# A change to a kernel

A Trainium2 kernel in Tile. Each change is traced through the code before it is run; then its result is given, and at the end why.

## The inputs

From the reference program:

~~~python
D_MODEL = 2048
BATCH = 1
SEQ = 256
DEPTH = 2
HEAD_DIM = 64
RWKV_HEADS = 16
NSA_HEADS = 16
D_RWKV = RWKV_HEADS * HEAD_DIM
D_NSA = NSA_HEADS * HEAD_DIM
D_MIX = D_RWKV + D_NSA
DECAY_LORA = 96
AAA_LORA = 96
MV_LORA = 64
GATE_LORA = 256
GN_EPS = 64e-5
NSA_KV_HEADS = 4
NSA_KV = NSA_KV_HEADS * HEAD_DIM
CMP_BLOCK = 32
CMP_STRIDE = 16
CMP_HIDDEN = 256
SEL_BLOCK = 64
N_SELECT = 8
WINDOW = 512
Q_BLOCK = 128
ROPE_THETA = 10000.0
NEG = -1e30
FORCE = 1e4
D_FF = 4 * D_MODEL
LN_EPS = 1e-5
DN_ALPHA = (2 * DEPTH) ** 0.25
DN_BETA = (8 * DEPTH) ** -0.25
RWKV_COLS = 3 * D_RWKV + DECAY_LORA + AAA_LORA + GATE_LORA
NSA_COLS = D_NSA + 6 * NSA_KV + 3 * NSA_HEADS
IN_COLS = RWKV_COLS + NSA_COLS
kernel_name = "hymba_rwkv7_nsa_deepnorm_adaln"
_drawn_inputs = setup_inputs
def setup_inputs(seed: int = 0) -> dict:
    key = jax.random.key(seed)
    keys = iter(jax.random.split(key, 40))
    nrm = lambda shape, s: jax.random.normal(next(keys), shape, jnp.float32) * s
    unif = lambda shape, lo, hi: jax.random.uniform(next(keys), shape, jnp.float32, lo, hi)
    L, D = DEPTH, D_MODEL
    return {
        "x": nrm((BATCH, SEQ, D), 1.0),
        "c": nrm((BATCH, D), 1.0),
        "w_ada": nrm((L, D, 6 * D), 0.2 * D ** -0.5),
        "b_ada": nrm((L, 6 * D), 0.02),
        "w_in": nrm((L, D, IN_COLS), D ** -0.5),
        "rwkv_mu": unif((L, RWKV_COLS), 0.0, 1.0),
        "rwkv_w0": unif((L, D_RWKV), -6.5, -1.5),
        "rwkv_w2": nrm((L, DECAY_LORA, D_RWKV), 0.5 * DECAY_LORA ** -0.5),
        "rwkv_a0": nrm((L, D_RWKV), 0.1),
        "rwkv_a2": nrm((L, AAA_LORA, D_RWKV), 0.5 * AAA_LORA ** -0.5),
        "rwkv_g2": nrm((L, GATE_LORA, D_RWKV), GATE_LORA ** -0.5),
        "rwkv_k_k": 0.85 + nrm((L, D_RWKV), 0.05),
        "rwkv_k_a": 1.0 + nrm((L, D_RWKV), 0.05),
        "rwkv_r_k": nrm((L, RWKV_HEADS, HEAD_DIM), 0.1),
        "rwkv_lnx_g": 1.0 + nrm((L, D_RWKV), 0.05),
        "rwkv_lnx_b": nrm((L, D_RWKV), 0.02),
        "rwkv_v0": nrm((L - 1, D_RWKV), 0.1),
        "rwkv_v1": nrm((L - 1, D_RWKV, MV_LORA), D_RWKV ** -0.5),
        "rwkv_v2": nrm((L - 1, MV_LORA, D_RWKV), 0.5 * MV_LORA ** -0.5),
        "nsa_cmp_pos": nrm((L, 2, CMP_BLOCK, HEAD_DIM), 0.1),
        "nsa_cmp_w1": nrm((L, 2, CMP_BLOCK * HEAD_DIM, CMP_HIDDEN), (CMP_BLOCK * HEAD_DIM) ** -0.5),
        "nsa_cmp_w2": nrm((L, 2, CMP_HIDDEN, HEAD_DIM), CMP_HIDDEN ** -0.5),
        "w_out": nrm((L, D_MIX, D), DN_BETA * D_MIX ** -0.5),
        "ln1_g": 1.0 + nrm((L, D), 0.05),
        "ln1_b": nrm((L, D), 0.02),
        "mlp_w1": nrm((L, D, D_FF), D ** -0.5),
        "mlp_w2": nrm((L, D_FF, D), DN_BETA * D_FF ** -0.5),
        "ln2_g": 1.0 + nrm((L, D), 0.05),
        "ln2_b": nrm((L, D), 0.02),
    }
def setup_inputs(seed=0):
    import zlib
    import numpy as np
    out = dict(_drawn_inputs(seed))
    spreads = {}
    factors = {'rwkv_w2': 8.0,
     'rwkv_a0': 6.341,
     'rwkv_k_k': 6.233,
     'rwkv_k_a': 5.112,
     'rwkv_lnx_g': 5.844,
     'rwkv_lnx_b': 8.0,
     'rwkv_v0': 8.0,
     'nsa_cmp_pos': 5.565}
    for name, (base, spread) in spreads.items():
        noise = np.random.default_rng([zlib.crc32(name.encode()), seed]).standard_normal(out[name].shape)
        drawn = base * np.exp(spread * noise) if base else spread * noise
        out[name] = __import__('jax').numpy.asarray(drawn.astype(out[name].dtype))
    for name, factor in factors.items():
        out[name] = (out[name] * factor).astype(out[name].dtype)
    return out
~~~

## The kernel

This version passes the check below. Parts that the changes do not touch are left out, as marked.

~~~python
import math
from contextlib import ExitStack, nullcontext
import numpy as np
import concourse.bacc as bacc
import concourse.bass as bass
import concourse.tile as tile
from concourse import mybir
from concourse.bass_utils import run_bass_kernel_spmd
FT = mybir.dt.float32
FR = mybir.dt.float32r
I32 = mybir.dt.int32
AF = mybir.ActivationFunctionType
OP = mybir.AluOpType
PSUM = bass.MemoryType.PSUM
D, T, NL, FF = 2048, 256, 2, 8192
ALPHA = float((2 * NL) ** 0.25)
LN_EPS, GN_EPS = 1e-5, 64e-5
NEG = -1e30
NC_CMP = 15
NS = 20
G1 = 7
LAM = -0.5 * math.exp(-0.5)
KORD = [0, 1, 2, 3, 8, 9, 10, 11, 12, 13, 14, 15, 4, 5, 6, 7]
PAIRS = [(4 * (2 * (j // 4)) + j % 4, 4 * (2 * (j // 4) + 1) + j % 4) for j in range(8)]
VOFF, _o = {}, 0
for _n, _w in (("bada", 96), ("mu", 28), ("w0", 8), ("a0", 8), ("kk", 8), ("ka", 8), ("rk", 8), ("lg", 8), ("lb", 8),
               ("v0", 8), ("l1g", 16), ("l1b", 16), ("l2g", 16), ("l2b", 16)):
    VOFF[_n] = (_o, _w)
    _o += _w
NV = _o
# ... lines 31 to 36 left out
NCST = _o
def constants():
    f = np.float32
    c = np.zeros((128, NCST), f)
    def put(n, v):
        o, w = COFF[n]
        c[:, o:o + w] = v
# ... lines 44 to 57 left out
    put("cos", np.tile(np.cos(ang).T, (4, 1)))
    put("sin", np.tile(np.sin(ang).T, (4, 1)))
# ... lines 60 to 72 left out
    put("o2048", f(1.0 / 2048))
    return c
def lay_out(a):
    f = np.float32
# ... lines 77 to 85 left out
    RW, NB = 3520, 3520 + 1024
# ... lines 87 to 90 left out
    order += list(range(2048, 3072))
    rk = lambda p: list(range(p * 128, p * 128 + 128)) + list(range(1024 + p * 128, 1024 + p * 128 + 128))
    order += [i for p in range(4) for i in rk(p)]
    for i in (0, 1, 2, 4):
        order += list(range(NB + i * 256, NB + i * 256 + 256))
    order += [i for p in range(4, 8) for i in rk(p)]
    order += list(range(NB + 768, NB + 1024)) + list(range(NB + 1280, NB + 1536))
    for j in range(8):
        for h in PAIRS[j]:
            order += list(range(RW + h * 64, RW + h * 64 + 64))
    order = np.array(order)
    assert len(order) == 6144
    w = np.concatenate([a["w_in"], np.zeros((NL, D, 1), f)], 2)[:, :, order]
    def normal(w):
        l, k, n = w.shape
        return w.reshape(l, k // 1024, 8, 128, n // 128, 128).transpose(0, 4, 1, 3, 2, 5).reshape(l, -1, 128, 1024)
    def kout(w, g):
        l, k, n = w.shape
        return w.reshape(l, k // (128 * g), g, 128, n).transpose(0, 1, 3, 2, 4).reshape(l, -1, 128, g * n)
    w0 = w[:1, :, :NS * 128].reshape(1, 8, 2, 128, NS // 4, 2, 256).transpose(0, 1, 4, 3, 5, 2, 6).reshape(1, -1, 128, 1024)
    win = [np.concatenate([w0, normal(w[:1, :, NS * 128:4608])], 1),
# ... lines 112 to 115 left out
    w = a["w_out"][:, np.array(rows)].reshape(NL, 16, 128, D)[:, KORD].reshape(NL, D, D)
    out["wout"] = np.concatenate([np.concatenate([normal(w[:1, :, :1024]), kout(w[1:, :, :1024], 1)], 0), normal(w[..., 1024:])], 1)
    w = a["mlp_w1"]
    out["w1"] = np.concatenate([kout(w[..., :1024], 1), normal(w[..., 1024:])], 1)
    w = a["mlp_w2"]
    out["w2"] = np.concatenate([normal(w[:, g * 2048:(g + 1) * 2048]) for g in range(4)], 1)
    ch = lambda v: v.reshape(NL, -1, 128).transpose(0, 2, 1)
    vec = np.zeros((NL, 128, NV), f)
    def put(n, v, l=slice(None)):
        o, wd = VOFF[n]
        vec[l, :, o:o + wd] = v
    put("bada", ch(a["b_ada"]))
    rcols = np.concatenate([order[:2560], order[3584:4608]])
    mu = np.concatenate([a["rwkv_mu"], np.zeros((NL, 6128 - 3520 + 1), f)], 1)[:, rcols]
    put("mu", ch(mu))
    for n, s in (("w0", "w0"), ("a0", "a0"), ("kk", "k_k"), ("ka", "k_a"), ("rk", "r_k"), ("lg", "lnx_g"), ("lb", "lnx_b")):
        put(n, ch(a["rwkv_" + s].reshape(NL, -1)))
    put("v0", a["rwkv_v0"].reshape(8, 128).T, 1)
    for n, s in (("l1g", "ln1_g"), ("l1b", "ln1_b"), ("l2g", "ln2_g"), ("l2b", "ln2_b")):
        put(n, ch(a[s]))
    out["vec"] = vec
    out["cst"] = constants()
    wa2 = np.stack([a["rwkv_w2"].reshape(NL, 96, 8, 128), a["rwkv_a2"].reshape(NL, 96, 8, 128)], 3)
    out["wa2"] = np.ascontiguousarray(wa2.transpose(0, 2, 1, 3, 4)).reshape(NL, 8, 96, 256)
    out["g2"] = np.ascontiguousarray(a["rwkv_g2"].reshape(NL, 2, 128, 8, 128).transpose(0, 3, 2, 1, 4)).reshape(NL, 8, 128, 256)
    out["v1"] = np.ascontiguousarray(a["rwkv_v1"].reshape(8, 128, 64).transpose(1, 0, 2)).reshape(128, 512)
    out["v2"] = np.ascontiguousarray(a["rwkv_v2"].reshape(64, 1024))
    out["cw1"] = np.ascontiguousarray(a["nsa_cmp_w1"].reshape(NL, 2, 4, 4, 128, 256).transpose(0, 1, 2, 4, 3, 5)).reshape(NL, 2, 4, 128, 1024)
    out["cw2"] = np.ascontiguousarray(a["nsa_cmp_w2"].reshape(NL, 2, 2, 128, 64).transpose(0, 3, 1, 2, 4)).reshape(NL, 128, 256)
    pos = a["nsa_cmp_pos"].reshape(NL, 2, 16, 2, 64).transpose(0, 4, 1, 3, 2).reshape(NL, 64, 64)
    out["pos"] = np.concatenate([pos, pos], 1)
    return {k: np.ascontiguousarray(v, dtype=f) for k, v in out.items()}
def tile_trunk(tc, ap, outT, dbg=None):
    nc = tc.nc
    V, A, G, PE, SY = nc.vector, nc.scalar, nc.gpsimd, nc.tensor, nc.sync
    with ExitStack() as ctx:
        sb = ctx.enter_context(tc.tile_pool(name="sb", bufs=1))
        psp = ctx.enter_context(tc.tile_pool(name="psp", bufs=1, space=PSUM))
        drp = ctx.enter_context(tc.tile_pool(name="drp", bufs=1, space=bass.MemoryType.DRAM))
        BUFS = {"S": 52, "OG": 4, "wf": 5, "wh": 4, "wl": 4, "UR": 8, "TM": 8, "BK": 8, "SV": 2, "QB": 2, "ZV": 2, "Us": 2, "rk": 4, "sh": 2,
                "loa": 1, "loc": 1, "sm": 1, "pc": 2, "tya": 6, "tyc": 6, "tyn": 8,}
        def st(tag, shape, dt=FT, name=None):
            if dbg is not None:
                dbg.setdefault("_sz", {})
                dbg["_sz"][tag] = max(dbg["_sz"].get(tag, 0), int(np.prod(shape[1:])) * 4 * BUFS.get(tag, 1))
            return sb.tile(shape, dt, name=name or tag, tag=tag, bufs=BUFS.get(tag, 1))
        def slab(dt=FT, name="slab"):
            return st("S", [128, T], dt, name)
        def mx(th, shape, name="mx"):
            return psp.tile(shape, FT, name=name, tag="mx" + th, bufs=1 if th in "mn" else 2)
        def accb(shape, name="acc", tag="acc"):
            return psp.tile(shape, FT, name=name, tag=tag, bufs=2)
        def tiny(th, n, dt=FT):
            return st("ty" + th, [128, n], dt)
        cst = st("cst", [128, NCST])
        SY.dma_start(cst, ap["cst"])
        cs = lambda n: cst[:, COFF[n][0]:COFF[n][0] + COFF[n][1]]
        ident = cs("ident")
        Dt = st("Dt", [128, 32, 32])
        G.memset(Dt, 0.0)
        ax_d = drp.tile([128, 16, T], FT, name="ax_d")
        v_d = [drp.tile([128, 8, T], FT, name=f"v_d{l}") for l in range(NL)]
        def mm(o, l, r, start=True, stop=True):
            return PE.matmul(o, l, r, start=start, stop=stop, skip_group_check=True)
        def dump(name, t):
            if dbg and name in dbg:
                SY.dma_start(dbg[name], t)
        def split(hi_src, lo_src=None):
            hi, lo = slab(FR, "hi"), slab(FR, "lo")
            A.copy(hi, hi_src)
            V.tensor_sub(lo, lo_src if lo_src is not None else hi_src, hi.bitcast(FT))
            return hi, lo
        def unit(src):
            wf = st("wf", [128, 1024])
            SY.dma_start(wf, src)
            out = []
            for i in range(2):
                wh, wl = st("wh", [128, 512], FR), st("wl", [128, 512], FR)
                s = slice(i * 512, i * 512 + 512)
                with tc.high_priority(1000000):
                    A.copy(wh, wf[:, s])
                    V.tensor_sub(wl, wf[:, s], wh.bitcast(FT))
                out.append((wh, wl))
            def part(o, n=128):
                s = slice(o % 512, o % 512 + n)
                return out[o // 512][0][:, s], out[o // 512][1][:, s]
            return part
        def mm3(o, w, x, first, last):
            (wh, wl), (xh, xl) = w, x
            mm(o, wh, xh, first, False)
            mm(o, wl, xh, False, False)
            mm(o, wh, xl, False, last)
        fill, done, count = [None], [0], [0]
        def block(src, u0, xs, evict, rot=False, prio=500000):
            bank = accb([128, 2, T])
            acc = bank[:, 0]
            for u in range(2):
                w = unit(src[u0 + u])
                for k in range(8):
                    mm3(acc, w(k * 128), xs[u * 8 + k], u + k == 0, u * 8 + k == 15)
                if fill[0]:
                    fill[0](1)
                count[0] += 1
            with tc.high_priority(prio):
                evict(acc, bank[:, 1]) if rot else evict(acc)
        def kouter(src, u0, xs, evict):
            accs = [accb([128, 2, T], tag=t) for t in ("acc", "acc", "mxc", "mxc")]
            for kt in range(16):
                w = unit(src[u0 + kt])
                for b in range(8):
                    mm3(accs[b // 2][:, b % 2], w(b * 128), xs[kt], kt == 0 and b % 2 == 0, kt == 15)
            with tc.high_priority(500000):
                for b in range(8):
                    evict(b, accs[b // 2][:, b % 2])
        def start(src, hs, ahead, sums):
            lead = (x for g in range(1, 8) for x in ahead(g))
            n, steps, off = 0, 0, 1
            for g in range(8):
                for j, s in enumerate(sums):
                    if j % 2 == 0:
                        w = unit(src[g * len(sums) // 2 + j // 2])
                    bank = accb([128, 2, T], tag=("acc", "mxc", "mxa")[j % 3])
                    for k in range(2):
                        for i in range(2):
                            mm3(bank[:, i], w(j % 2 * 512 + k * 256 + i * 128), hs[2 * g + k], k + i == 0, k == 1)
                            n += 1
                            while steps < off + n // len(sums):
                                next(lead, None)
                                steps += 1
# ... lines 245 to 247 left out
                        else:
                            V.tensor_add(s, s, bank)
        def rsqrt(y, v, t):
            V.tensor_scalar(y.bitcast(I32), v.bitcast(I32), -0.5, 1597463007.0, op0=OP.mult, op1=OP.add)
            for _ in range(3):
                V.tensor_mul(t, y, y)
                V.scalar_tensor_tensor(t, t, -0.5, v, op0=OP.mult, op1=OP.mult)
                V.scalar_tensor_tensor(y, t, 1.5, y, op0=OP.add, op1=OP.mult)
        def head_rsqrt(th, sq, ind, floor):
            tp = mx(th, [128, 2, 2], "tp")
            for i in range(2):
                mm(tp[:, i], sq[:, i * 128:i * 128 + 128], ind)
            v, y, t = tiny(th, 4), tiny(th, 4), tiny(th, 4)
            V.tensor_scalar(v, tp.rearrange("p a b -> p (a b)"), floor, None, op0=OP.max)
            rsqrt(y, v, t)
            ex = st("ex" + th, [128, 4, 64])
            V.tensor_copy(ex, y[:, :, None].to_broadcast([128, 4, 64]))
            b = mx(th, [128, T], "rb")
            for i in range(2):
                PE.transpose(b[:, i * 128:i * 128 + 128], ex[:, 2 * i:2 * i + 2].rearrange("p a b -> p (a b)"), ident)
            return b
        vecs, mods, modh = [], [], st("modh", [128, 96])
        for l in range(NL):
            v = st(f"vec{l}", [128, NV])
            SY.dma_start(v, ap["vec"][l])
            vecs.append(v)
            mods.append((st(f"mod{l}", [128, 96]), modh))
        def vc(l, n, i=None, w=1):
            o, wd = VOFF[n]
            return vecs[l][:, o:o + wd] if i is None else vecs[l][:, o + i:o + i + w]
        def cond_half(h, after):
            cb, th = st("SV", [128, 1024], name="cond"), st("QB", [128, 1024], name="condt")
            src = ap["c"]
            SY.dma_start(cb, bass.AP(tensor=src.tensor, offset=src.offset + h * 1024, ap=[[0, 128], [1, 1024]]))
            A.activation(th, cb, AF.Tanh, scale=0.5)
            with tc.issue_after(after):
                V.scalar_tensor_tensor(cb, th, 1.0, cb, op0=OP.add, op1=OP.mult)
            return cb
        gate = [None]
        def ada(l, b, h, cb):
            wa = st("QB", [128, 1024], name="wa")
            SY.dma_start(wa, ap["wada"][l, b, :, h * 1024:h * 1024 + 1024])
            mod, half = mods[l]
            init = vc(l, "bada", b) if h == 0 else half[:, b:b + 1]
            dst = (half if h == 0 else mod)[:, b:b + 1]
            with tc.issue_after(gate[0]) if gate[0] else nullcontext():
                V.tensor_tensor_reduce(wa, wa, cb, 0.5, init, OP.mult, OP.add, dst)
        MODG = {n: i * 16 for i, n in enumerate(("sh_m", "sc_m", "gt_m", "sh_f", "sc_f", "gt_f"))}
        def md(l, n, i=0, w=16):
            return mods[l][0][:, MODG[n] + i:MODG[n] + i + w]
        cT, cTt = st("cT", [128, 16]), tiny("n", 16)
        SY.dma_start(cT, ap["cT"])
        A.activation(cTt, cT, AF.Tanh, scale=0.5)
        V.scalar_tensor_tensor(cT, cTt, 1.0, cT, op0=OP.add, op1=OP.mult)
        V.tensor_scalar(cT, cT, 0.5, None, op0=OP.mult)
        one_sc = st("osc0", [128, 16])
        hs = []
        def ada_pe(src, u0, dst, bank, tag, n, gs):
            gv = bank([128, 512], "gv")
            for q in range(4):
                ws = []
                for u in range(4 * q // n, 4 * (q + 1) // n):
                    w = st(tag, [128, n, 512], name="wap")
                    part = src[u0 + u * n // 2].rearrange("p (a b) -> p a b", a=2)
                    SY.dma_start(w, part if n == 2 else part[:, u % 2:u % 2 + 1])
                    ws += [w[:, k] for k in range(n)]
                def part_mm(c):
                    kt = 4 * q + c
                    return mm(gv[c * 32:c * 32 + 32], cT[:, kt:kt + 1].to_broadcast([128, 32]), ws[c], q == 0, q == 3).ins
                with tc.issue_after(part_mm(3)), tc.high_priority(3000000):
                    for c in range(3):
                        part_mm(c)
                yield
            w = 512 // len(gs)
            for i, g in enumerate(gs):
                gs[i] = st(g, [128, w], name="gs")
                A.copy(gs[i], gv[:, i * w:i * w + w])
            gt = gv.rearrange("p (a b) -> p a b", a=4)
            for i in range(4):
                PE.transpose(gt[:, i], gs[i * 128 // w][:, i * 128 % w:i * 128 % w + 128], ident)
            V.tensor_reduce(dst, gt[:, :, 0:128:32], axis=mybir.AxisListType.X, op=OP.add)
        def first(g):
            m4 = tiny("n", 4)
            yield from ada_pe(ap["wad0"], 8 * g, m4, lambda *a: mx("nm"[g % 2], *a), "UR", 1, ["QN"])
            xs = []
            for kt in (2 * g, 2 * g + 1):
                xs.append(st("BK", [128, T], name="xin"))
                SY.dma_start(xs[-1], ap["xT"][:, kt])
            with tc.high_priority(2000000):
                operands(g, m4, xs)
        def operands(g, m4, xs):
            ks = slice(2 * g, 2 * g + 2)
            V.tensor_add(md(0, "sh_m")[:, ks], m4[:, 0:2], vc(0, "bada", MODG["sh_m"] + 2 * g, 2))
            V.tensor_add(md(0, "sc_m")[:, ks], m4[:, 2:4], vc(0, "bada", MODG["sc_m"] + 2 * g, 2))
            V.tensor_scalar(one_sc[:, ks], md(0, "sc_m")[:, ks], 1.0, None, op0=OP.add)
            for kt, x in zip((2 * g, 2 * g + 1), xs):
                hi, lo, h = slab(FR, "hhi"), slab(FR, "hlo"), st("sh", [128, T + 1], name="h")
                A.activation(hi, x, AF.Identity, bias=md(0, "sh_m", kt, 1), scale=one_sc[:, kt:kt + 1])
                V.tensor_scalar(h[:, :T], x, one_sc[:, kt:kt + 1], md(0, "sh_m", kt, 1), op0=OP.mult, op1=OP.add)
                V.tensor_sub(lo, h[:, :T], hi.bitcast(FT))
                hs.append((hi, lo))
        for l in range(NL):
            dv = st(f"dv", [128, 28 + 8 * 5], name="dv")
# ... lines 351 to 356 left out
            def shifted(acc, b, dst):
                t = st("sh", [128, T + 1], name="sht")
                G.memset(t[:, 0:1], 0.0)
                A.mul(t[:, 1:T + 1], acc, vc(l, "mu", b))
                V.scalar_tensor_tensor(dst, acc, omu[:, b:b + 1], t[:, 0:T], op0=OP.mult, op1=OP.add)
            lora, vT, rkt = {}, [None] * 8, {}
            def ev0(b, acc):
                t = st(f"lx{b}", [128, T]) if b < 4 else slab(name="vT") if b < 12 else st("rk", [128, T])
                shifted(acc, b, t)
                if b < 4:
                    lora[b] = t
                elif b < 12:
                    vT[b - 4] = t
                else:
                    rkt[b - 12] = t
            if l == 0:
                with tc.manual_schedule(engines={PE.engine}):
                    for _ in first(0):
                        pass
                    sums = [st("TM", [128, 2, T], name="sum") for _ in range(6)]
                    pair = st("SV", [128, 2, 2, T], name="sum")
                    sums += [pair[:, 0], pair[:, 1]] + [st("TM", [128, 2, T], name="sum") for _ in range(2)]
                    start(win, hs, first, sums)
                for b in range(16):
# ... lines 381 to 396 left out
            if l > 0:
                v1 = st("QB", [128, 8, 64], name="v1")
                v2 = st("QB", [64, 1024], name="v2")
                SY.dma_start(v2, ap["v2"])
                SY.dma_start(v1, ap["v1"].rearrange("p (a b) -> p a b", a=8))
# ... lines 402 to 406 left out
                for p in range(8):
                    vf = st("BK", [128, T], name="vf")
                    SY.dma_start(vf, v_d[0][:, p])
                    z = mx("nm"[p % 2], [128, T], "pv2")
# ... lines 411 to 420 left out
            def rwkv_a(pi, p, r, k, H):
                vt = slab(name="vt")
                SY.dma_start(vt, v_d[l][:, pi])
                wa = st("loa", [96, 256], name="wa2")
                SY.dma_start(wa, ap["wa2"][l, pi])
                zw, za = mx("a", [128, T], "zw"), mx("a", [128, T], "za")
                mm(zw, wa[:, 0:128], lora[0][0:96])
                mm(za, wa[:, 128:256], lora[1][0:96])
                th, cum, P = st("a1", [128, T]), st("a2", [128, T]), st("a3", [128, 4, 65])
                Pi = th
# ... lines 431 to 454 left out
                A.copy(bk[64:128, :, 2], bk[64:128, :, 0])
                V.scalar_tensor_tensor(sq, r, vc(l, "rk", pi), kp, op0=OP.mult, op1=OP.mult)
                halves = [(slice(h * 64, h * 64 + 64), slice(64 - h * 64, 128 - h * 64)) for h in range(2)]
                mts = [mx("a", [128, 4, 128], "mt") for h in range(2)]
                for h, (me, ot) in enumerate(halves):
                    ur, tm = st("UR", [128, 4, 128]), st("TM", [128, 4, 128])
                    H["UR"][p][h], H["TM"][p][h] = ur, tm
                    G.memset(tm, 0.0)
                    V.tensor_mul(ur[me, :, 0:64], c4(kkn)[me], P[me, :, 0:64])
                    V.tensor_mul(ur[me, :, 64:128], c4(r)[me], P[me, :, 1:65])
                for c in range(4):
                    for h, (me, ot) in enumerate(halves):
                        mm(mts[h][:, c], bk[me, c, h:h + 2].rearrange("p a b -> p (a b)"), H["UR"][p][h][me, c])
                for h, (me, ot) in enumerate(halves):
                    ur, tm, mt = H["UR"][p][h], H["TM"][p][h], mts[h]
                    rm = cs("rmask")
                    V.tensor_mul(ur[ot], mt[ot], rm[ot, None, :].to_broadcast([64, 4, 128]))
# ... lines 472 to 478 left out
                    for c in range(4):
                        PE.transpose(tp[:, c], bk[me, c, h:h + 2].rearrange("p a b -> p (a b)"), ident[me, me])
                    bt = st("BK", [128, 4, 64])
                    H["BK"][p][h] = bt
                    A.copy(bt, tp)
                vp = mx("a", [64, 4, 2, 64], "vp")
                for c in range(4):
                    mm(vp[:, c].rearrange("p a b -> p (a b)"), vt[:, c * 64:c * 64 + 64], cs("cent"))
                A.copy(H["SV"][0][64:128, p], vp[:, :, 0])
                A.copy(H["SV"][1][0:64, p], vp[:, :, 1])
                bp = mx("a", [128, T], "bonus")
                mm(bp, cs("bones"), sq)
                V.tensor_mul(vt, bp, vt)
                H["bv"][p] = vt
            def rwkv_b(H):
                Mu, Tt = st("QB", [128, 32, 32], name="Mu"), st("QB", [128, 32, 32], name="Tt")
                V.transpose(Mu.rearrange("p a b -> p (a b)"), Dt.rearrange("p a b -> p (a b)"))
                G.memset(Tt, 0.0)
                G.memset(Tt.rearrange("p a b -> p (a b)")[:, 0:1024:33], 1.0)
                tmp = st("Sc", [128, 256], name="fs")
                for j in range(31):
# ... lines 500 to 503 left out
                    V.tensor_sub(Tt[:, j + 1:32, 0:w], Tt[:, j + 1:32, 0:w], x)
                O1 = st("QB", [128, 32, 32], name="O1")
                V.transpose(O1.rearrange("p u t -> p t u"), Tt)
                for h in range(2):
                    for q in range(2):
                        r0 = h * 64 + q * 32
                        for p in range(4):
                            (A.copy if q == 0 else V.tensor_copy)(H["TM"][p][h][r0:r0 + 32, :, q * 32:q * 32 + 32],
                                                                 O1[r0:r0 + 32, p * 4:p * 4 + 4])
                O2 = st("QB", [128, 32, 32], name="O2")
                V.transpose(O2.rearrange("p u c -> p c u"), Tt.rearrange("p i c -> p c i"))
                for h in range(2):
                    q0, q1 = h * 64, h * 64 + 32
                    hp = mx("c", [128, 4, 4, 32], "hp")
                    for p in range(4):
                        for c in range(4):
                            mm(hp[q1:q1 + 32, p, c], H["TM"][p][h][q0:q0 + 32, c, 32:64], O2[q0:q0 + 32, p * 4 + c])
                    hsb = st("QB", [128, 4, 4, 32], name="hsb")
                    A.copy(hsb[q1:q1 + 32], hp[q1:q1 + 32])
                    xp = mx("c", [128, 4, 4, 32], "xp")
                    for p in range(4):
                        for c in range(4):
                            mm(xp[q0:q0 + 32, p, c], hsb[q1:q1 + 32, p, c], H["TM"][p][h][q1:q1 + 32, c, 32:64])
                    for p in range(4):
                        A.mul(H["TM"][p][h][q0:q0 + 32, :, 32:64], xp[q0:q0 + 32, p], -1.0)
            def rwkv_c(H):
                SV = H["SV"]
                og = H["og"] = [st("OG", [128, T], name="og") for _ in range(4)]
                Sc = st("Sc", [128, 4, 64])
                G.memset(Sc, 0.0)
                for h in range(2):
                    G.memset(SV[h][h * 64:h * 64 + 64, :, 0], 0.0)
                for c in range(4):
                    up = mx("c", [128, 4, 64], "up")
                    for p in range(4):
                        for h in range(2):
                            mm(up[h * 64:h * 64 + 64, p], H["UR"][p][h][:, c, 0:64], SV[h][:, p, c])
                    us = st("Us", [128, 4, 64])
                    A.copy(us, up)
                    zp = mx("c", [128, 4, 64], "zp")
                    for p in range(4):
                        for h in range(2):
                            mm(zp[h * 64:h * 64 + 64, p], H["TM"][p][h][:, c, 0:64], us[:, p])
                    ZV = [st(f"ZV", [128, 4, 64]) for _ in range(2)]
                    for h in range(2):
                        me, ot = slice(h * 64, h * 64 + 64), slice(64 - h * 64, 128 - h * 64)
                        G.tensor_copy(ZV[h][ot], SV[h][ot, :, c])
                        if h == 0:
                            A.mul(ZV[h][me], zp[me], -1.0)
                        else:
                            V.tensor_scalar(ZV[h][me], zp[me], -1.0, None, op0=OP.mult)
                    if c < 3:
                        sp = mx("c", [128, 4, 64], "sp")
                        for p in range(4):
                            for h in range(2):
                                mm(sp[h * 64:h * 64 + 64, p], H["BK"][p][h][:, c], ZV[h][:, p])
                        t = st("Us", [128, 4, 64], name="snew")
                        V.tensor_add(t, sp, Sc)
# ... lines 562 to 601 left out
            def half_in(half):
                H = {"UR": [[None] * 2 for _ in range(4)], "TM": [[None] * 2 for _ in range(4)], "BK": [[None] * 2 for _ in range(4)],
# ... lines 604 to 615 left out
            def half_out(half, H):
                rwkv_b(H)
                rwkv_c(H)
                rwkv_out(H, half)
            def mid_ada(g):
                m4 = st("m4", [128, 4])
                if g < G1:
                    yield from ada_pe(ap["wad1"], 8 * g, m4, lambda *a: mx("m", *a), "wf", 2, ["S", "S"])
                else:
                    yield from ada_pe(ap["wad1"], 8 * g, m4, lambda *a: mx("c", *a), "UR", 1, ["QN"])
                o = 32 + 4 * g
                V.tensor_add(mods[0][0][:, o:o + 4], m4, vc(0, "bada", o, 4))
            ada_gen = (x for g in range(12 if l == 0 else 0) for x in mid_ada(g))
            def extra(n):
                for _ in range(n):
                    next(ada_gen, None)
                    done[0] += 1
            def spread(n):
                want[0] += 4 * G1 / (72 - 2 * NS)
                while done[0] < min(int(want[0]), 4 * G1):
                    extra(1)
# ... lines 637 to 639 left out
            def rope(acc, rp, dst):
                x = st("n1", [128, T], name="rx")
                A.copy(x, acc)
                mm(rp, cs("rot"), x, False, True)
                V.tensor_mul(x, x, cs("cos"))
                s = st("n2", [128, T], name="rsn")
                V.tensor_mul(s, rp, cs("sin"))
                V.tensor_add(dst, x, s)
# ... lines 648 to 662 left out
            def compress_in(kv):
                kcp = st("QN", [128, 16, 4, 16], name="kcp")
                G.memset(kcp[:, :, :, NC_CMP:16], 0.0)
                for g in range(4):
                    rows = slice((g % 2) * 64, (g % 2) * 64 + 64)
                    for jj in range(2):
                        src = cin[kv][g // 2]
                        s = bass.AP(tensor=src.tensor, offset=src[rows, jj:jj + 1].offset, ap=[[src.ap[0][0], 64], [2, 16], [16, NC_CMP]])
                        V.tensor_add(kcp[jj * 64:jj * 64 + 64, :, g, 0:NC_CMP], s, pos[rows, kv, jj, :, None].to_broadcast([64, 16, NC_CMP]))
                return kcp
            def compress(kv, kcp):
                hid = mx("n", [128, 256], "hid")
                for q in range(4):
                    w = st("wf", [128, 4, 256], name="cw1")
                    SY.dma_start(w, ap["cw1"][l, kv, q].rearrange("p (a b) -> p a b", a=4))
                    for j in range(4):
# ... lines 679 to 724 left out
            for q in range(8):
                w = unit(win[u + q])
                for k in range(2):
                    xh, xl = hs[2 * q + k]
                    wh, wl = w(k * 512, 512)
                    for i in range(2):
                        c = slice(i * 128, i * 128 + 128)
                        mm(va[i], xh[:, c], wh, q + k == 0, False)
                        mm(va[i], xl[:, c], wh, False, False)
                        mm(va[i], xh[:, c], wl, False, q + k == 8)
            u += 8
            Vt = []
            for i in range(2):
                Vt.append([slab(name="Vt") for _ in range(2)])
                for a in range(2):
                    A.copy(Vt[i][a], va[i][:, a * T:a * T + T])
            last_ins, last_max = [None], [None]
            def attend(j, q):
# ... lines 743 to 767 left out
                o = mx("n", [128, T], "ot")
                mm(o, vcb[:, gp], cts, True, False)
                am = cs("amask")
                rows = [slice(h * 64, h * 64 + 64) for h in range(2)]
                for br in range(2):
# ... lines 773 to 775 left out
                    if last_max[0]:
                        tc.add_manual_dep(ins, last_max[0].name, mybir.DependencyInfo(mybir.DependencyClass.Sync, mybir.DependencyReason.DATA), reason="pair")
# ... lines 778 to 781 left out
                    P = st("a9" if br else "sm", [128, 2, 384], name="P")
# ... lines 783 to 795 left out
                    for i in range(2):
# ... lines 797 to 802 left out
                        last_ins[0] = (A.copy if i == 0 else V.tensor_copy)(pts, pt).ins
                        out = lambda h: mm(o[rows[h], 128 * i:T], Vt[i][br][:, gp * 128 + h * 64:gp * 128 + h * 64 + 64], pts[:, h], False, i == 1)
                        with tc.issue_after(out(0).ins), tc.high_priority(3000000):
                            out(1)
                mix[8 + j] = q
                A.copy(q, o)
            for j in range(8):
                q = st("rk" if j < 4 else "S", [128, T], name="q")
                block(win, u, hs, lambda acc, rp: rope(acc, rp, q), True)
                u += 2
# ... lines 813 to 815 left out
            mix = [split(mix[j]) for j in KORD]
            cc = [cond_half(h, last_ins[0]) for h in range(2)]
            assert u == 96
            if dbg:
# ... lines 820 to 823 left out
            def norm_start():
                return {"t": [], "s0": None, "sd": None, "sq": None}
            def add_sq(N, d):
                if N["sq"] is None:
                    N["sq"] = st("a3", [128, T], name="sq")
                    A.activation(N["sq"], d, AF.Square)
                else:
                    x = st("a7", [128, T], name="d2")
                    A.activation(x, d, AF.Square)
                    V.tensor_add(N["sq"], N["sq"], x)
            def norm_add(N, t):
                m = len(N["t"])
                N["t"].append(t)
                if m == 1:
                    N["s0"] = st("a1", [128, T], name="s0")
                    V.tensor_add(N["s0"], N["t"][0], t)
                elif 1 < m < 8:
                    V.tensor_add(N["s0"], N["s0"], t)
                if m == 7:
                    mp = mx("n", [128, T], "m0p")
                    mm(mp, cs("o1024").to_broadcast([128, 128]), N["s0"])
                    N["m0"] = st("a2", [128, T], name="m0")
                    A.copy(N["m0"], mp)
                    for x in N["t"]:
                        V.tensor_sub(x, x, N["m0"])
                        add_sq(N, x)
                elif m >= 8:
                    V.tensor_sub(t, t, N["m0"])
                    if m == 8:
                        N["sd"] = st("a5", [128, T], name="sd")
                        V.tensor_copy(N["sd"], t)
                    elif m < 15:
                        V.tensor_add(N["sd"], N["sd"], t)
                    if m < 15:
                        add_sq(N, t)
                if m == 14:
                    tp = N["tp"] = mx("n", [128, 2, 2], "ltp")
                    for a, x in enumerate((N["sd"], N["sq"])):
                        for i in range(2):
                            mm(tp[:, a, i:i + 1], x[:, i * 128:i * 128 + 128], cs("o2048"), a + i == 0, False)
            def keep_warm(ins, n):
                idle = mx("c", [128, T], "idle")
                with tc.issue_after(ins):
                    for _ in range(n):
                        mm(idle, ident, cst[:, 0:T])
            def norm_end(N, emit, last=False):
                with tc.high_priority(3000000):
                    tp = N["tp"]
                    sq = st("a7", [128, T], name="d2")
                    A.activation(sq, N["t"][15], AF.Square)
                    for a, x in enumerate((N["t"][15], sq)):
                        for i in range(2):
                            ins = mm(tp[:, a, i:i + 1], x[:, i * 128:i * 128 + 128], cs("o2048"), False, a + i == 2).ins
                    if not last:
                        keep_warm(ins, 4)
                    dm, v, t, ab = (tiny("n", n) for n in (2, 2, 2, 4))
                    A.activation(t, tp[:, 0], AF.Square)
                    V.tensor_copy(dm, tp[:, 0])
                    V.scalar_tensor_tensor(v, tp[:, 1], LN_EPS, t, op0=OP.add, op1=OP.subtract)
                    rsqrt(ab[:, 0:2], v, t)
                    V.tensor_mul(ab[:, 2:4], ab[:, 0:2], dm)
                    AB = mx("m", [128, 2, 2, 128], "AB")
                    for a in range(2):
                        for i in range(2):
                            ins = PE.transpose(AB[:, a, i], ab[:, 2 * a + i:2 * a + i + 1].to_broadcast([128, 128]), ident).ins
                    if not last:
                        keep_warm(ins, 3)
                fl = lambda x: x.rearrange("p a b -> p (a b)")
                A_, B_ = fl(AB[:, 0]), fl(AB[:, 1])
                if last:
                    cp = st("SV", [128, 2, T], name="ABs")
                    A.copy(cp.rearrange("p a b -> p (a b)"), AB.rearrange("p a i b -> p (a i b)"))
                with tc.manual_schedule(engines={A.engine}) if last else nullcontext():
                    for m in range(16):
                        d = N["t"][m]
                        if last and m % 3 == 2:
                            G.tensor_mul(d, d, cp[:, 0])
                            G.tensor_sub(d, d, cp[:, 1])
                        else:
                            V.tensor_mul(d, d, A_)
                            V.tensor_sub(d, d, B_)
                        emit(m, d)
            def affine(n, g, b, sc, sh):
                dvv = st("dv", [128, 4, 16], name=n)
                o = tiny("n", 16)
                V.tensor_scalar(o, sc, 1.0, None, op0=OP.add)
                V.tensor_mul(dvv[:, 0], g, o)
                V.tensor_mul(dvv[:, 1], b, o)
                V.tensor_add(dvv[:, 1], dvv[:, 1], sh)
                V.tensor_scalar(dvv[:, 2], g, ALPHA, None, op0=OP.mult)
                V.tensor_scalar(dvv[:, 3], b, ALPHA, None, op0=OP.mult)
                return dvv
            def modulated(m, xn, dv4, hs):
                hi, lo, h = slab(FR, "hhi"), slab(FR, "hlo"), st("sh", [128, T + 1], name="h")
                A.activation(hi, xn, AF.Identity, bias=dv4[:, 1, m:m + 1], scale=dv4[:, 0, m:m + 1])
                V.tensor_scalar(h[:, :T], xn, dv4[:, 0, m:m + 1], dv4[:, 1, m:m + 1], op0=OP.mult, op1=OP.add)
                hs.append((hi, lo))
                return V.tensor_sub(lo, h[:, :T], hi.bitcast(FT))
            ada_todo = [(0, b) for b in range(80, 96)] + [(1, b) for b in range(76)] if l == 0 else [(1, b) for b in range(76, 96)]
            quota = [0.0, len(ada_todo) / 121 if l == 0 else 0.2]
            def some_ada(n):
                quota[0] += n * quota[1]
                while quota[0] >= 1:
                    quota[0] -= 1
                    if ada_todo:
                        al, b = ada_todo.pop(0)
                        for h in range(2):
                            ada(al, b, h, cc[h])
            og1 = st("og1", [128, 16])
            V.tensor_scalar(og1, md(l, "gt_m"), 1.0, None, op0=OP.add)
            N = norm_start()
            res = [st("UR", [128, 2, T], name="res") for _ in range(8)]
            def ev_out(m, acc):
                x = st("BK", [128, T], name="axr")
                if l == 0:
                    SY.dma_start(x, ap["xT"][:, m])
                    A.mul(x, x, ALPHA)
                else:
                    SY.dma_start(x, ax_d[:, m])
                t = res[m // 2][:, m % 2]
                V.scalar_tensor_tensor(t, acc, og1[:, m:m + 1], x, op0=OP.mult, op1=OP.add)
                norm_add(N, t)
            if l > 0:
                some_ada(20)
            dv4 = affine("aff1", vc(l, "l1g"), vc(l, "l1b"), md(l, "sc_f"), md(l, "sh_f"))
            wout = ap["wout"][l]
            if l > 0:
                kouter(wout, 0, mix, ev_out)
            for m in range(8 if l > 0 else 0, 16):
                block(wout, 2 * m, mix, lambda acc: ev_out(m, acc), prio=3000000 if m == 15 else 500000)
                if l == 0 and m < 6:
                    some_ada(1)
            hs = []
            def emit1(m, xn):
                gate[0] = modulated(m, xn, dv4, hs).ins
                A.activation(xn, xn, AF.Identity, bias=dv4[:, 3, m:m + 1], scale=dv4[:, 2, m:m + 1])
            norm_end(N, emit1)
            if dbg and f"h{l}" in dbg:
                for m in range(16):
                    SY.dma_start(dbg[f"h{l}"][:, m], hs[m][0].bitcast(FT))
            y = [st("TM", [128, 2, T], name="y") for _ in range(8)]
            og2 = st("og2", [128, 16])
            N = norm_start()
            w1, w2 = ap["w1"][l], ap["w2"][l]
            for g in range(4):
                if g == 3 and l == 0:
                    dv4 = affine("aff2", vc(l, "l2g"), vc(l, "l2b"), md(1, "sc_m"), md(1, "sh_m"))
                hid = [None] * 16
                def ev_hid(b, acc):
                    hi, lo = (st("BK" if b < 4 else "OG" if b < 6 else "rk" if b < 8 else "S", [128, T], FR, n) for n in ("hi", "lo"))
                    t = st(("n1", "n2", "a6", "c6")[b % 4], [128, T], name="relu2")
                    A.activation(t, acc, AF.Relu)
                    A.activation(hi, t, AF.Square)
                    A.activation(t, t, AF.Square)
                    gate[0] = V.tensor_sub(lo, t, hi.bitcast(FT)).ins
                    hid[b] = (hi, lo)
                for b in range(16):
                    if g == 0 and b < 8:
                        if b == 0:
                            kouter(w1, 0, hs, ev_hid)
                        continue
                    block(w1, 2 * (g * 16 + b), hs, lambda acc: ev_hid(b, acc))
                    some_ada(1)
                for m in range(16):
                    yt = y[m // 2][:, m % 2]
                    def ev_y(acc):
                        if g == 0:
                            A.copy(yt, acc)
                        elif g < 3:
                            gate[0] = V.tensor_add(yt, yt, acc).ins
                        else:
                            gate[0] = V.tensor_add(yt, yt, acc).ins
                            if m == 0:
                                V.tensor_scalar(og2, md(l, "gt_f"), 1.0, None, op0=OP.add)
                            t = res[m // 2][:, m % 2]
                            V.scalar_tensor_tensor(t, yt, og2[:, m:m + 1], t, op0=OP.mult, op1=OP.add)
                            norm_add(N, t)
                    block(w2, g * 32 + 2 * m, hid, ev_y, prio=3000000 if g * 16 + m == 63 else 500000)
                    some_ada(1)
            some_ada(1000)
            if l == 0:
                hs = []
                def emit2(m, xn):
                    modulated(m, xn, dv4, hs)
                    A.activation(xn, xn, AF.Identity, bias=dv4[:, 3, m:m + 1], scale=dv4[:, 2, m:m + 1])
                    SY.dma_start(ax_d[:, m], xn)
                norm_end(N, emit2)
            else:
                def emit3(m, xn):
                    A.activation(xn, xn, AF.Identity, bias=vc(l, "l2b", m), scale=vc(l, "l2g", m))
                    SY.dma_start(outT[:, m], xn)
                norm_end(N, emit3, True)
def kernel(**inputs):
    arrays = lay_out(inputs)
    nc = bacc.Bacc("TRN2", target_bir_lowering=False, num_devices=1)
    aps = {n: nc.dram_tensor("in_" + n, a.shape, FT, kind="ExternalInput").ap() for n, a in arrays.items()}
    outT = nc.dram_tensor("outT", (128, 16, T), FT, kind="ExternalOutput").ap()
    with tile.TileContext(nc) as tc:
        tile_trunk(tc, aps, outT)
    r = run_bass_kernel_spmd(nc, [{"in_" + n: a for n, a in arrays.items()}], core_ids=[0])
    o = np.asarray(r.results[0]["outT"])
    return np.ascontiguousarray(o.transpose(1, 0, 2).reshape(D, T).T)[None]
~~~

## The check

Each version is built for the chip and then run in the instruction-level simulator with its race detector on. The run must end, and the outputs must be finite and agree with the reference within bounds. A version can fail by a data race, a semaphore race, a deadlock, NaN or inf, wrong values, a read of memory that it has not written, or a refusal by the build. The simulator fills memory that was never written with NaN and refuses most reads of bytes that still belong to an earlier tile. Tile gives a tile its slot at its first write; tiles of one tag take their slots in the order in which the code first writes them, while other ready work may be reordered; a deadlock over slots is found when the kernel is built. The race detector takes semaphore waits and drains, with what follows from them, as order. Queue order serves between TensorE's matmuls and transposes, except in the row-tile case below; on another engine it does not order a compute instruction's write after an earlier compute instruction's read, whatever the distance. It also counts as data races, when nothing orders them, two engines on one PSUM bank and 32-partition quadrant, reads included; two matmuls from different row tiles of one tiling mode into one bank and quadrant; and two Pool instructions in which different Q7 cores both read or both write the same 16 partitions, the cores being counted from each operand's start partition. A wait on an engine's compute instruction covers its earlier compute instructions. Most reads of SBUF or PSUM bytes last written under another tensor's name are refused, padding included.

## Change 1, to the kernel above

~~~diff
--- before.py
+++ after.py
@@ -152,7 +152,7 @@
         sb = ctx.enter_context(tc.tile_pool(name="sb", bufs=1))
         psp = ctx.enter_context(tc.tile_pool(name="psp", bufs=1, space=PSUM))
         drp = ctx.enter_context(tc.tile_pool(name="drp", bufs=1, space=bass.MemoryType.DRAM))
-        BUFS = {"S": 52, "OG": 4, "wf": 5, "wh": 4, "wl": 4, "UR": 8, "TM": 8, "BK": 8, "SV": 2, "QB": 2, "ZV": 2, "Us": 2, "rk": 4, "sh": 2,
+        BUFS = {"S": 52, "OG": 4, "wf": 5, "wh": 4, "wl": 4, "UR": 8, "TM": 8, "BK": 8, "SV": 2, "QB": 5, "ZV": 2, "Us": 2, "rk": 4, "sh": 2,
                 "loa": 1, "loc": 1, "sm": 1, "pc": 2, "tya": 6, "tyc": 6, "tyn": 8,}
         def st(tag, shape, dt=FT, name=None):
             if dbg is not None:
@@ -284,9 +284,11 @@
                 V.scalar_tensor_tensor(cb, th, 1.0, cb, op0=OP.add, op1=OP.mult)
             return cb
         gate = [None]
-        def ada(l, b, h, cb):
+        def ada_load(l, b, h):
             wa = st("QB", [128, 1024], name="wa")
             SY.dma_start(wa, ap["wada"][l, b, :, h * 1024:h * 1024 + 1024])
+            return l, b, h, wa
+        def ada_sum(l, b, h, wa, cb):
             mod, half = mods[l]
             init = vc(l, "bada", b) if h == 0 else half[:, b:b + 1]
             dst = (half if h == 0 else mod)[:, b:b + 1]
@@ -920,15 +922,18 @@
                 hs.append((hi, lo))
                 return V.tensor_sub(lo, h[:, :T], hi.bitcast(FT))
             ada_todo = [(0, b) for b in range(80, 96)] + [(1, b) for b in range(76)] if l == 0 else [(1, b) for b in range(76, 96)]
-            quota = [0.0, len(ada_todo) / 121 if l == 0 else 0.2]
-            def some_ada(n):
+            ada_todo = [(al, b, h) for al, b in ada_todo for h in range(2)]
+            quota = [0.0, len(ada_todo) / 118 if l == 0 else 0.4]
+            landed = []
+            def some_ada(n, lag=3):
                 quota[0] += n * quota[1]
-                while quota[0] >= 1:
+                while quota[0] >= 1 and (ada_todo or landed):
                     quota[0] -= 1
                     if ada_todo:
-                        al, b = ada_todo.pop(0)
-                        for h in range(2):
-                            ada(al, b, h, cc[h])
+                        landed.append(ada_load(*ada_todo.pop(0)))
+                    if len(landed) > (lag if ada_todo else 0):
+                        w = landed.pop(0)
+                        ada_sum(*w, cc[w[2]])
             og1 = st("og1", [128, 16])
             V.tensor_scalar(og1, md(l, "gt_m"), 1.0, None, op0=OP.add)
             N = norm_start()
@@ -944,7 +949,7 @@
                 V.scalar_tensor_tensor(t, acc, og1[:, m:m + 1], x, op0=OP.mult, op1=OP.add)
                 norm_add(N, t)
             if l > 0:
-                some_ada(20)
+                some_ada(20, 0)
             dv4 = affine("aff1", vc(l, "l1g"), vc(l, "l1b"), md(l, "sc_f"), md(l, "sh_f"))
             wout = ap["wout"][l]
             if l > 0:
@@ -1000,7 +1005,7 @@
                             norm_add(N, t)
                     block(w2, g * 32 + 2 * m, hid, ev_y, prio=3000000 if g * 16 + m == 63 else 500000)
                     some_ada(1)
-            some_ada(1000)
+            some_ada(1000, 0)
             if l == 0:
                 hs = []
                 def emit2(m, xn):
@@ -1015,7 +1020,7 @@
                 norm_end(N, emit3, True)
 def kernel(**inputs):
     arrays = lay_out(inputs)
-    nc = bacc.Bacc("TRN2", target_bir_lowering=False, num_devices=1)
+    nc = bacc.Bacc("TRN2", target_bir_lowering=False, num_devices=1, dynamic_dma_scratch_size=1024)
     aps = {n: nc.dram_tensor("in_" + n, a.shape, FT, kind="ExternalInput").ap() for n, a in arrays.items()}
     outT = nc.dram_tensor("outT", (128, 16, T), FT, kind="ExternalOutput").ap()
     with tile.TileContext(nc) as tc:
~~~

### Trace

1. The diff, hunk by hunk.
- Hunk 1: `BUFS["QB"]` goes from 2 to 5; SBUF tag QB.
- Hunk 2: `ada` splits into `ada_load` (DMA into a QB tile `wa`) and `ada_sum` (`tensor_tensor_reduce` into `modh` or `mod{l}`).
- Hunk 3: `ada_todo` becomes a list of (layer, block, half); the rates become `len/118` and 0.4; a FIFO `landed` delays each sum by `lag=3` loads.
- Hunks 4 and 5: `some_ada(20, 0)` and `some_ada(1000, 0)`.
- Hunk 6: `dynamic_dma_scratch_size=1024` is passed to the builder.

2. SBUF space. The largest printed QB tile is `[128, 1024]` fp32, 4096 B per partition, so three more slots add 12,288 B. The Trainium skill, "SBUF — State Buffer", gives 224 KiB active per partition, less a 16 KiB carveout for the software descriptor rings. If the new argument counts bytes per partition, 16,384 − 1,024 = 15,360 B are freed, 3,072 B more than QB takes. The printed lines do not give the unit, and the full total cannot be formed.

3. Does a smaller scratch starve a DMA? The Trainium skill, "DMA: Bandwidth & Descriptors", states that those rings are written by GpSimd for DMAs it issues, and that the hardware path never touches them. Every printed `dma_start` is `SY.dma_start`. Lines left out of `attend`, `compress`, `half_in` and the `rwkv_*` functions may hold others; that is not decided here.

4. Layer 0 lists and calls. `ada_todo` has (16 + 76) × 2 = 184 entries; the rate is 184/118 = 1.5593. Entry e (from 1): e = 1..32 are (0, 80..95), writing `gt_f` columns 80..95 of `mod0`. Entry (1, b, h) is e = 33 + 2b + h. Calls to `some_ada(1)`: 6 in the `wout` loop (`m < 6`); g = 0 has 8 for `w1` (b = 8..15, the first eight `continue`) and 16 for `w2`; g = 1 and 2 have 32 each. That is 6 + 24 + 64 = 94 before g = 3, 110 after its `w1` blocks, 126 in all.

5. The inner loop by hand, `lag=3`. Trip 1: load e1, `len(landed)` = 1, no sum. Trips 2 and 3 likewise. Trip 4: load e4, length 4 > 3, sum e1. Trip k sums e(k−3). Trip 184 loads the last entry; `ada_todo` is now empty, the threshold is 0, and e181 is summed. Trips 185..187 sum e182..e184. Call 118 brings the cumulative quota to about 184; three more trips need 187/1.5593 = 119.9, so call 120, or 121 with rounding. Everything is summed before call 126, and `some_ada(1000, 0)` finds both lists empty.

6. Does h = 1 read `half[:, b]` before h = 0 writes it? The list is built `for al, b in ada_todo for h in range(2)`, and both lists use `pop(0)`, so `dst = half[:, b:b+1]` for h = 0 is traced before `init = half[:, b:b + 1]` for h = 1. Tile draws that read-after-write edge. `cc[w[2]]` picks index 2 of `(l, b, h, wa)`, which is h, and `ada_sum(*w, cb)` matches the five parameters.

7. Readers of the mods in layer 0.
- `affine("aff1", ...)` reads `sc_f`, `sh_f` (columns 48..79) and `og1` reads `gt_m` (32..47) of `mod0`. `mid_ada` writes `o = 32 + 4 * g` for g = 0..11, columns 32..79, untouched by the change.
- `affine("aff2", ..., md(1, "sc_m"), md(1, "sh_m"))` at g = 3 reads `mod1` columns 0..31, needing (1, 31, 1), e = 33 + 62 + 1 = 96. After 94 calls floor(94 × 1.5593) = 146 trips have run, so 143 entries are summed, above 96.
- `og2` at g = 3, m = 0 reads `gt_f` of `mod0`, entries up to 32; long done by call 110.

8. Layer 1. `ada_todo` has 20 × 2 = 40 entries, b = 76..95, rate 0.4. `og1` reads `gt_m` of `mod1`, columns 32..47, written in layer 0. `some_ada(20, 0)` adds `20 * 0.4` = 8.0: eight trips, each loading and, since 1 > 0, summing at once. That covers b = 76..79, both halves. `affine("aff1")` follows and reads `sc_f`, columns 64..79 (64..75 from layer 0) and `sh_f`, 48..63. The last column needed, 79, is written on trip 8, exactly in time.

9. Layer 1, `gt_f`. 32 entries remain; `some_ada(1)` in the `wout` loop is skipped (`l == 0` only). They need 32 trips to load; trip 32 empties the list and sums the 29th, and three more finish: 35 trips, 35/0.4 = 87.5, call 88. The calls before `og2` at g = 3, m = 0 number 24 + 64 + 16 = 104. Columns 80..95 are complete 16 calls early, which absorbs float rounding of the quota.

10. QB slots: can a load wait for ever? A `wa` is released after its reduce. At most four are live in trace order (three landed plus the new load), against five slots. Load k needs a slot freed by sum k−5 at the latest, traced at trip k−2, earlier than the load. Other printed QB users: `condt` (two tiles, allocated before any `some_ada` of the layer and freed after the `scalar_tensor_tensor` in `cond_half`), and `v1`, `v2`, `Mu`, `Tt`, `O1`, `O2`, `hsb`, all outside the stretch where `landed` is non-empty, because step 5 drains it within the layer. `cc` tiles sit in SV, unchanged.

11. The gate. `ada_sum` runs under `tc.issue_after(gate[0])`, with `gate[0]` read when the sum is traced; it is always a VectorE instruction traced earlier, so the edge points backward. Could a `wa` load blocked on a slot hold up a `wf` load on the sync queue that the gate needs? The load waits on a sum traced at least two trips before it, whose gate and weight loads are traced earlier still. A cycle would need the scheduler to queue the load ahead of those; it allocates the slot at the write, from the free pool, and one slot is spare.

12. Races and operands. The DMA into `wa` and the in-place reduce `V.tensor_tensor_reduce(wa, wa, cb, ...)` keep their operands, both starting at partition 0. Slot reuse goes through tile release, which depends on all accessors. No PSUM bank or manual wait changes. The arithmetic per column is the same two reduces in the same order.

13. Weighing. No printed line produces a fault. Residual risks, in order: a build refusal from space or the new scratch argument (steps 2, 3), then a slot deadlock on QB (step 11). The riskiest access is `affine("aff1")` reading column 79 of `mod1`, closed by `some_ada(20, 0)` with rate 0.4 giving eight load-and-sum trips. The forecast is a pass.

Verdict before the run: it passes the check (chance of passing: 85 in 100).

### Result

The version passed the check. It also gave the right result on a Trainium2 chip.

## Why change 1 passed

A near version read memory that it had not written, or went out of bounds:

~~~text
RuntimeError: Attempt to read data for sbuf tensor mod1_76 (id: 12) accessed memory that's partially uninitialized
~~~

From that version to this one:

~~~diff
--- before.py
+++ after.py
@@ -928,9 +928,9 @@
             def some_ada(n, lag=3):
                 quota[0] += n * quota[1]
-                while quota[0] >= 1 and (ada_todo or len(landed) > lag):
+                while quota[0] >= 1 and (ada_todo or landed):
                     quota[0] -= 1
                     if ada_todo:
                         landed.append(ada_load(*ada_todo.pop(0)))
-                    if len(landed) > lag:
+                    if len(landed) > (lag if ada_todo else 0):
                         w = landed.pop(0)
                         ada_sum(*w, cc[w[2]])
~~~

The weak place is the end of the delayed queue. With `lag=3` three loads sit in `landed` unsummed, and something must drain them once `ada_todo` is empty. The rule comes from the code: `len(landed) > (lag if ada_todo else 0)` drops the threshold to 0, and `(ada_todo or landed)` keeps the loop running until the queue is empty.

In the near version `some_ada(1)` stops with three entries left. In layer 1 these are (1, 94, 1), (1, 95, 0) and (1, 95, 1), so columns 94 and 95 of `mod1` stay unwritten until `some_ada(1000, 0)` after the MLP loop. `og2` reads `md(l, "gt_f")`, columns 80..95, earlier, at g = 3, m = 0. The message names `mod1` as partly uninitialized but not the reader; `og2` is the only printed read of columns 94 and 95 of `mod1` traced before that drain. Layer 0 is unharmed there: its leftovers, `mod1` columns 74 and 75, are summed by `some_ada(1000, 0)` before layer 1 reads them.

In this version the 32 remaining entries take 35 trips at rate 0.4, about call 88, and `og2` follows call 104.

The trace in hindsight. Step 9 decided it: 35 trips, call 88, against 104 calls before `og2`, resting on the drop to lag 0 worked out in step 5. Step 11 is false in one word: `gate[0]` is not always a VectorE instruction. In the printed code it is `None` until `emit1` first sets it, so the six sums traced in the `wout` loop of layer 0 run under `nullcontext()`, which adds no edge and changes nothing in the result.

Step 13 ranked column 79 under `some_ada(20, 0)` as the riskiest access; the near version shows the sharper one was the `gt_f` read by `og2`. Steps 2 and 3 left the space total and unprinted DMAs open, step 10 covered printed QB users only, and step 11 rested on scheduler behaviour. The build, the simulator run and the right result on the chip settle space, the scratch size and the QB deadlock doubt for this version.

To carry over. When loads are queued ahead of their consumers by a fixed lag, run the loop past the last load and find the call that drains the tail. Compare that call with the first read of the last columns written, in every layer.
